# A change to a kernel

A Trainium2 kernel in Tile. Each change is traced through the code before it is run; then its result is given, and at the end why.

## The inputs

From the reference program:

~~~python
D_MODEL = 1024
BATCH = 1
SEQ = 2048
DEPTH = 1
DEC_BATCH = 1
DEC_SEQ = 32
PAST_LEN = 2048
CHUNK = 64
Q_BLOCK = 128
SB_HEADS = 8
SB_HEAD_DIM = 64
SB_WIDTH = SB_HEADS * SB_HEAD_DIM
SSM_HEADS = 8
SSM_HEAD_DIM = 64
SSM_WIDTH = SSM_HEADS * SSM_HEAD_DIM
SSM_GROUPS = 2
SSM_HEADS_PER_GROUP = SSM_HEADS // SSM_GROUPS
D_STATE = 128
CONV_WIDTH = 4
CONV_DIM = SSM_WIDTH + 2 * SSM_GROUPS * D_STATE
MIX_WIDTH = SB_WIDTH + SSM_WIDTH
D_FF = -(-8 * D_MODEL // (3 * 256)) * 256
N_MOD = 6
SPLITS = [SB_WIDTH, 2 * SB_WIDTH, 3 * SB_WIDTH, 3 * SB_WIDTH + SSM_WIDTH,
          3 * SB_WIDTH + SSM_WIDTH + CONV_DIM]
IN_DIM = 3 * SB_WIDTH + SSM_WIDTH + CONV_DIM + SSM_HEADS
EPS = 1e-6
kernel_name = "hybrid_stickbreak_ssd_adaln_stream_step"
~~~

The reference program's inputs, by name, type and shape:

~~~text
x_prompt: float32 [1, 2048, 1024]
x_sample: float32 [1, 32, 1024]
cache_k: float32 [1, 1, 2048, 8, 64]
cache_v: float32 [1, 1, 2048, 8, 64]
state_conv: float32 [1, 1, 3, 1024]
state_ssm: float32 [1, 1, 8, 64, 128]
c_prompt: float32 [1, 1024]
c_sample: float32 [1, 1024]
w_ada: float32 [1, 1024, 6144]
b_ada: float32 [1, 6144]
g_norm1: float32 [1, 1024]
w_in: float32 [1, 1024, 3080]
g_q: float32 [1, 64]
g_k: float32 [1, 64]
g_attn_out: float32 [1, 512]
conv_w: float32 [1, 4, 1024]
conv_b: float32 [1, 1024]
dt_bias: float32 [1, 8]
a_log: float32 [1, 8]
d_skip: float32 [1, 8]
g_ssm_out: float32 [1, 512]
w_out: float32 [1, 1024, 1024]
g_norm2: float32 [1, 1024]
w_gate: float32 [1, 1024, 2816]
w_up: float32 [1, 1024, 2816]
w_down: float32 [1, 2816, 1024]
~~~

## The kernel

This version passes the check below. Parts that the changes do not touch are left out, as marked.

~~~python
from contextlib import ExitStack
import concourse.bass as bass
import concourse.tile as tile
from concourse import mybir
from concourse.masks import make_identity
F32 = mybir.dt.float32
F32R = mybir.dt.float32r
AF = mybir.ActivationFunctionType
ALU = mybir.AluOpType
AX = mybir.AxisListType
PSUM = bass.MemoryType.PSUM
DRAM = bass.MemoryType.DRAM
P = 128
D = 1024
KB = 8
SEQ = 2048
DEC = 32
PAST = 2048
NT = SEQ + DEC
NH = 8
DFF = 2816
NQ = 4
SQ = 1
EPS = 1e-6
WP = 2112
BIG = -1e30
def body(tc, nc, I, O):
    V, A, G, PE = nc.vector, nc.scalar, nc.gpsimd, nc.tensor
    ctx = ExitStack()
    with ctx:
        cp = ctx.enter_context(tc.tile_pool(name="cp", bufs=1))
        dr = ctx.enter_context(tc.tile_pool(name="dr", bufs=1, space=DRAM))
        wp = ctx.enter_context(tc.tile_pool(name="wp", bufs=2))
        sm = ctx.enter_context(tc.tile_pool(name="sm", bufs=4))
        dpool = [None]
        rpool = [wp, 2]
        def dense_ps(name="d"):
            return dpool[0].tile([P, 512], F32, tag="d", name=name)
        def load(dst, src):
            nc.sync.dma_start(dst, src)
        def store(dst, src):
            nc.sync.dma_start(dst, src)
        def split(h, l, src, eng=None):
            A.activation(h, src, AF.Copy)
            (eng or V).tensor_tensor(l, src, h.bitcast(F32), op=ALU.subtract)
        wcfg = [[G], 0]
        def wsplit(h, l, src, n, engs):
            c = 0
            while c < n:
                e = n if n - c < 640 else c + 512
                wcfg[1] += 1
                split(h[:, c:e], l[:, c:e], src[:, c:e], engs[wcfg[1] % len(engs)])
                c = e
        def wtiles():
            r = rpool[0].tile([P, WP], F32, tag="wr", name="wr", bufs=rpool[1])
            h = wp.tile([P, WP], F32R, tag="wh", name="wh", bufs=3)
            l = wp.tile([P, WP], F32R, tag="wl", name="wl", bufs=3)
            return r, h, l
        def piece(parts, n, engs=None):
            r, h, l = wtiles()
            for view, src in parts:
                load(view(r), src)
            wsplit(h, l, r, n, engs or wcfg[0])
            return h, l
        class Pieces:
            def __init__(self, thunks, look=1):
                self.t, self.q, self.look = list(thunks), [], look
            def fill(self, n):
                while self.t and len(self.q) < n:
                    self.q.append(self.t.pop(0)())
            def get(self):
                self.fill(1)
                r = self.q.pop(0)
                self.fill(self.look)
                return r
        def opiece(k0, hf, g, pool=None):
            if pool is None:
                r, h, l = wtiles()
            else:
                r = rpool[0].tile([P, WP], F32, tag="wr", name="wr", bufs=rpool[1])
                h, l = (pool.tile([P, 2048], F32R, tag=t, name=t, bufs=1) for t in ("oh", "ol"))
# ... lines 82 to 88 left out
        def kpiece(w, c0, n=256, extra=None, engs=None):
            tot = n + (extra[1] - extra[0] if extra else 0)
            kv = lambda t: t[:, : KB * tot].rearrange("p (k c) -> p k c", k=KB)
            parts = [(lambda t: kv(t)[:, :, 0:n], w[:, c0:c0 + n].rearrange("(k p) c -> p k c", p=P))]
            if extra:
                parts.append((lambda t: kv(t)[:, :, n:tot], w[:, extra[0]:extra[1]].rearrange("(k p) c -> p k c", p=P)))
            h, l = piece(parts, KB * tot, engs)
            return kv(h), kv(l)
        def mm3(out, pairs):
            n = len(pairs)
            for i, (sh, sl, mh, ml) in enumerate(pairs):
                PE.matmul(out, lhsT=sh, rhs=mh, start=(i == 0), stop=False)
                PE.matmul(out, lhsT=sh, rhs=ml, start=False, stop=False)
                PE.matmul(out, lhsT=sl, rhs=mh, start=False, stop=(i == n - 1))
        def rstd(dst, src, scale, eps):
            w = src.shape[-1]
            p = src.shape[0]
            t = sm.tile([P, 8], F32, tag="rs", name="rs")
            V.tensor_scalar(t[:p, :w], src, scale, eps, op0=ALU.mult, op1=ALU.add)
            G.tensor_tensor(dst, t[:p, :w], mhalf[:p, :w], op=ALU.pow)
        ident = cp.tile([P, P], F32, name="ident")
        make_identity(nc, ident)
        mhalf = cp.tile([P, 8], F32, name="mhalf")
        G.memset(mhalf, -0.5)
        one1 = cp.tile([P, 1], F32, name="one1")
        G.memset(one1, 1.0)
        KT = dr.tile([2, 4, P, SEQ], F32, name="KT")
        QT = dr.tile([2, 4, P, SEQ], F32, name="QT")
        VS = dr.tile([SEQ, NH, 2, 64], F32, name="VS")
        KTs = dr.tile([PAST // P + 1, 2, 64, 4, 2, P], F32, name="KTs")
        QTs = dr.tile([2, 4, P, DEC], F32, name="QTs")
        VSs = dr.tile([PAST + DEC, NH, 2, 64], F32, name="VSs")
        mixT = dr.tile([2, 4, P, NT], F32, name="mixT")
        h2D = dr.tile([2, KB, P, NT], F32, name="h2D")
        x1D = dr.tile([NT, D], F32, name="x1D")
        accD = dr.tile([NQ, 8, 512], F32, name="accD")
        accDs = dr.tile([8, DEC], F32, name="accDs")
        modD = dr.tile([48, 2, P], F32, name="modD")
        oD = dr.tile([DEC, 512], F32, name="oD")
        cols = cp.tile([P, P], F32, name="cols")
        mods = cp.tile([P, 48, 2], F32, name="mods")
        A1 = cp.tile([P, KB, 2], F32, name="A1")
        A2 = cp.tile([P, KB, 2], F32, name="A2")
        rsS = cp.tile([P, 20], F32, name="rsS")
        gac, gsc = cols[:, 104:108], cols[:, 108:112]
        def zps(name="z"):
            return pz.tile([P, 512], F32, tag="z", name=name)
        def tps(name="t"):
            return pT.tile([P, 512], F32, tag="t", name=name)
        NA = 3
# ... lines 139 to 141 left out
        def scan_tiles(at_, na=NA):
            aT = [at_.tile([P, 2, 257], F32, tag="aT", name=f"aT{i}", bufs=na) for i in range(na)]
            d1 = [at_.tile([P, 2, 257], F32, tag="d1", name=f"d1_{i}", bufs=2) for i in range(2)]
            for t in aT + d1:
                G.memset(t, 0.0)
            return aT, d1
        def scan(at_, aT, z, n, dd, first, end, mask, ns=2):
# ... lines 149 to 151 left out
            b = at_.tile([P, 2, 256], F32, tag="b", name="b", bufs=nb)
# ... lines 153 to 164 left out
            Pt = at_.tile([P, 2, 257], F32, tag="P", name="Pt", bufs=2)
# ... lines 166 to 176 left out
        def sums(sq, hp, n):
            t = tps()
            nb = (n + P - 1) // P
            m = min(n, P)
            for b in range(nb):
                PE.matmul(t[:m, b:b + 1], lhsT=sq[:, b * P:b * P + m], rhs=one1, start=True, stop=True)
            V.tensor_copy(stat[:m, hp, :nb], t[:m, :nb])
        def attn(g, at_, pre):
# ... lines 185 to 187 left out
            def front(hd, kc):
                hp, r0 = hd // 2, (hd % 2) * 64
                if kc == top:
                    Q = at_.tile([P, 512], F32R, tag="Q", name="Q", bufs=2)
                    for i in range(2):
                        load(Q[i * 64:(i + 1) * 64].bitcast(F32), QT[i, hp, r0:r0 + 64, g * 512:(g + 1) * 512])
                    heads[hd] = [Q, po.tile([P, 512], F32, tag="o", name="o")]
                Q = heads[hd][0]
                K = at_.tile([P, 2, 256], F32R, tag="K", name="K", bufs=3)
# ... lines 197 to 199 left out
                Vt = at_.tile([P, 2, P], F32R, tag="V", name="Vt", bufs=3)
# ... lines 201 to 216 left out
            def back(hd, kc, ws, Vt):
# ... lines 218 to 221 left out
                for kb in (1, 0):
# ... lines 223 to 226 left out
                    hh = at_.tile([P, 512], F32R, tag="hh", name="hh", bufs=2)
                    ll = at_.tile([P, 512], F32R, tag="ll", name="ll", bufs=2)
# ... lines 229 to 237 left out
                if kc == 0:
                    hp = hd // 2
                    if hd % 2 == 0:
                        heads["a"] = at_.tile([P, 512], F32, tag="ao", name="ao", bufs=1)
                    ao = heads["a"]
                    tmp = at_.tile([P, 512], F32, tag="P", name="otmp", bufs=2)[0:64]
                    A.activation(tmp, o[64:128, :], AF.Copy)
                    V.tensor_tensor(ao[r0:r0 + 64, :], o[0:64, :], tmp, op=ALU.add)
                    if hd % 2 == 1:
# ... lines 247 to 249 left out
                        sq = at_.tile([P, 512], F32, tag="P", name="sq", bufs=2)
# ... lines 251 to 263 left out
        def attn_s(at_):
            aT, d1 = scan_tiles(at_, 2)
            Qz = []
            for hs in range(2):
                qz = at_.tile([P, 4, P], F32R, tag="qz", name="qz", bufs=2)
# ... lines 269 to 275 left out
            os_ = [po.tile([P, 512], F32, tag="o", name="os0"), zps("os1")]
            chunks = [(PAST, DEC)] + [(c * 256, 256) for c in range(7, -1, -1)]
            for ci, (c0, n) in enumerate(chunks):
                z = zps()
                zv = z.rearrange("p (a b) -> p a b", a=2)[:, :, :n]
                for hs in range(2):
                    Ks = at_.tile([P, 2, 4, 2, P], F32R, tag="Ks", name="Ks", bufs=2)
# ... lines 283 to 296 left out
                for kb, kn in kbs:
# ... lines 298 to 300 left out
                    hh = at_.tile([P, 256], F32R, tag="hh", name="hh", bufs=2)
                    ll = at_.tile([P, 256], F32R, tag="ll", name="ll", bufs=2)
                    split(hh[:kn, :256], ll[:kn, :256], t[:kn, :256])
                    Vs = at_.tile([P, D], F32R, tag="Vs", name="Vs", bufs=2)
# ... lines 305 to 310 left out
            for hs in range(2):
                for h4 in range(4):
                    tmp = at_.tile([P, 64], F32, tag="ot2", name="ot2", bufs=2)
# ... lines 314 to 319 left out
            ot = at_.tile([DEC, 512], F32, tag="P", name="ot", bufs=2)
# ... lines 321 to 326 left out
            sq = at_.tile([P, 4, DEC], F32, tag="P", name="sq", bufs=2)
# ... lines 328 to 332 left out
        def blocks(n):
            return [(b, b * P, min(P, n - b * P)) for b in range((n + P - 1) // P)]
        def gate_row(pool, m, hf, s, bufs):
            gr = pool.tile([P, 512], F32, tag="gr", name="gr", bufs=bufs)
            load(gr.rearrange("p (m c) -> p m c", m=4), modD[m + hf * 4:m + hf * 4 + 4, s].unsqueeze(0).to_broadcast([P, 4, P]))
            return gr
        def wssm(fs):
            W = [opiece(4, 0, gsc), opiece(4, 1, gsc, fs)]
            grs = [[gate_row(fs, 16, hf, s, 4) for s in range(2)] for hf in range(2)]
            for g in range(NQ + 1):
                t0, n, s = (g * 512, 512, 0) if g < NQ else (SEQ, DEC, 1)
                xsrc = I["x_prompt"][0, t0:t0 + n] if s == 0 else I["x_sample"][0]
                for b, c, m in blocks(n):
                    sH, sL = (fs.tile([P, 4, P], F32R, tag=x, name=x, bufs=3) for x in ("sH", "sL"))
                    for i, t in enumerate((sH, sL)):
                        load(t[:, :, :m].bitcast(F32), mixT[i, :, :, t0 + c:t0 + c + m].rearrange("k p t -> p k t"))
                    xt = fs.tile([P, D], F32, tag="xt", name="xt", bufs=3)
                    load(xt[:m], xsrc[c:c + m])
                    cc = g * 4 + b
                    for hf in range(2):
# ... lines 353 to 356 left out
                        x1 = fs.tile([P, 512], F32, tag="x1", name="x1", bufs=2)
# ... lines 358 to 361 left out
        class Wout:
            def __init__(self, g, at_, psum):
                self.g, self.at, self.psum = g, at_, psum
                self.t0, self.n, self.s = (g * 512, 512, 0) if g < NQ else (SEQ, DEC, 1)
                self.tb = blocks(self.n)
            def tile(self, tag, name, dt=F32):
                nb = {"K": 3, "b": 5, "Q": 2, "P": 2, "hh": 2, "ll": 2, "aT": NA}[tag] if self.g < NQ else 2
                w = 514 if tag == "aT" else 512
                return self.at.tile([P, w], dt, tag=tag, name=name, bufs=nb)[:, :512]
            def x1_load(self, i):
                b, c, m = self.tb[i % len(self.tb)]
                hf = i // len(self.tb)
                t = self.tile("K" if i < 3 and self.g < NQ else "b", "x1")
                load(t[:m], x1D[self.t0 + c:self.t0 + c + m, hf * 512:(hf + 1) * 512])
                self.x1[hf, b] = t
            def gate(self, hf):
                t = self.tile("Q", "gr")
                load(t.rearrange("p (m c) -> p m c", m=4), modD[16 + hf * 4:20 + hf * 4, self.s].unsqueeze(0).to_broadcast([P, 4, P]))
                self.gr.append(t)
            def pre(self):
                self.pf = Pieces([lambda hf=hf: opiece(0, hf, gac) for hf in range(2)])
                self.pf.fill(1)
                self.x1, self.gr = {}, []
                self.gate(0)
                if self.g < NQ:
                    for i in range(3):
                        self.x1_load(i)
            def norm2(self, b, c, m):
# ... lines 390 to 393 left out
                rs = sm.tile([P, 1], F32, tag="rsd", name="rsd")
                rstd(rs[:m], ss[:m, 0:1], 1.0 / D, EPS)
                xn = [self.tile("aT", "xn") for _ in range(2)]
# ... lines 397 to 400 left out
                for hf in range(2):
# ... lines 402 to 406 left out
                    hx = v4(self.tile("P", "hx"))
# ... lines 408 to 414 left out
                    hl = [v4(self.tile(x, "hl", F32R)) for x in ("hh", "ll")]
# ... lines 416 to 419 left out
            def run(self):
# ... lines 421 to 425 left out
                ra = sm.tile([P, 4], F32, tag="ra", name="ra", bufs=2)
                V.tensor_reduce(ra[:m0, :nb], stat[:m0, :, :nb].rearrange("p h b -> p b h"), axis=AX.X, op=ALU.add)
                rstd(ra[:m0, :nb], ra[:m0, :nb], 1.0 / 512, EPS)
                self.ss = {b: sm.tile([P, 2], F32, tag="s2", name="s2", bufs=8) for b, _, _ in tb}
                yield 3000
                lag = []
                for hf in range(2):
                    wh, wl = self.pf.get()
                    for b, c, m in tb:
                        ps = self.psum()
                        mm3(ps[:m], [(mH[:, k, c:c + m], mL[:, k, c:c + m], wh[:, k, :], wl[:, k, :]) for k in range(4)])
                        tm = self.tile("P", "tm")
# ... lines 438 to 449 left out
        NP_ = DFF // 256
        dv = lambda t: t[:, :2048].rearrange("p (b c) -> p b c", b=2)
        def down(i):
            h, l = piece([(dv, I["w_down"][0, i * 256:(i + 1) * 256].rearrange("(b p) c -> p b c", p=P))], 2048)
            return dv(h), dv(l)
        PW = Pieces([t for g in range(NQ) for i in range(NP_)
                     for t in (lambda i=i: kpiece(I["w_gate"][0], i * 256), lambda i=i: kpiece(I["w_up"][0], i * 256),
                               lambda i=i: down(i))])
        def load_h(g, fp, ex):
            hp, hw = (ex, 544) if g == NQ - 1 else (fp, 512)
            hT = [[hp.tile([P, hw], F32R, tag=f"h{i}{k}", name=f"h{i}{k}", bufs=1) for k in range(KB)] for i in range(2)]
            for k in range(KB):
                for i in range(2):
                    load(hT[i][k].bitcast(F32), h2D[i, k, :, g * 512:g * 512 + hw])
            return hT
        def ffn(g, fp, late, hT):
# ... lines 466 to 470 left out
            ya = fp.tile([P, 4, D], F32, tag="ya", name="ya", bufs=1)
            yas = ex.tile([DEC, D], F32, name="yas") if last else None
            acc = lambda b: ya[:, b, :] if b < 4 else yas
            grs = {}
            def act(sg, n0, n, aH, aL, sH, sL):
                e = min(n, 512 - n0)
                split(aH[:, n0:n0 + e], aL[:, n0:n0 + e], sg[:, :e])
                if e < n:
                    split(sH, sL, sg[:, e:n])
            def residual():
# ... lines 481 to 483 left out
                def fetch():
                    hf, (b, c, m, tt) = items[len(xl_)]
                    if b in (0, 4):
                        s = 1 if b == 4 else 0
                        grs[s, hf] = gate_row(ex if b == 4 else fp, 40, hf, s, 2)
                    xt = (ex or fp).tile([P, 512], F32, tag="xf", name="xf", bufs=nx)
                    load(xt[:m], x1D[tt:tt + m, hf * 512:(hf + 1) * 512])
                    xl_.append(xt)
# ... lines 492 to 502 left out
            def step(r):
                if r is not None:
                    next(r, None)
            nxt = None
            for pi in range(NP_):
# ... lines 508 to 512 left out
                for j in range(2):
                    cs_ = slice(j * P, (j + 1) * P)
                    aH = fp.tile([P, 512], F32R, tag="aH", name="aH", bufs=4)
                    aL = fp.tile([P, 512], F32R, tag="aL", name="aL", bufs=4)
                    sH, sL = (ex.tile([P, DEC], F32R, tag=x, name=x, bufs=4) for x in ("asH", "asL")) if last else (None, None)
                    for n0, n in halves:
                        pg = dense_ps("pg")
                        mm3(pg[:, :n], [(gh[:, k, cs_], gl[:, k, cs_], hT[0][k][:, n0:n0 + n], hT[1][k][:, n0:n0 + n]) for k in range(KB)])
                        sg = fp.tile([P, 512], F32, tag="sg", name="sg", bufs=2)
# ... lines 522 to 539 left out
                for b, c, m, tt in tbs:
                    for hf in range(2):
                        ps = dense_ps("py")
# ... lines 543 to 550 left out
                        else:
                            yt = fp.tile([P, 512], F32, tag="sg", name="yt", bufs=2)
# ... lines 553 to 557 left out
        def part(g, at_):
            abuf[0] = 5
            w = Wout(g, at_, zps)
            yield from attn(g, at_, w.pre)
            yield from w.run()
        def part_s():
            with tc.tile_pool(name="ats", bufs=1) as at_:
                abuf[0] = 2
                yield from attn_s(at_)
            with tc.tile_pool(name="wos", bufs=1) as wo:
                w = Wout(NQ, wo, zps)
                w.pre()
                yield from w.run()
        with ExitStack() as pa:
            ap = pa.enter_context(tc.tile_pool(name="ap", bufs=2))
            pr_ = ExitStack()
            rp = pr_.enter_context(tc.tile_pool(name="rp", bufs=1, side="right"))
            pm = pr_.enter_context(tc.tile_pool(name="pm", bufs=6, space=PSUM, side="right"))
            dpool[0] = ctx.enter_context(tc.tile_pool(name="pdA", bufs=2, space=PSUM))
            def mps(name="m"):
                return pm.tile([P, 512], F32, tag="m", name=name)
            kp = pa.enter_context(tc.tile_pool(name="kp", bufs=1))
            def load_a(dst, src):
                nc.scalar.dma_start(dst, src)
            rows = ap.tile([P, P], F32, tag="rows", name="rows", bufs=1)
            rowc = kp.tile([16, P], F32, name="rowc")
# ... lines 584 to 587 left out
            colc = kp.tile([P, 16], F32, name="colc")
# ... lines 589 to 591 left out
            cs = sm.tile([P, 16], F32, tag="cs", name="cs", bufs=1)
# ... lines 593 to 595 left out
            cpk = ap.tile([P, KB, 4], F32R, name="cpk", bufs=1)
            A.activation(cpk[:, :, 0:2], csv, AF.Copy)
            V.tensor_tensor(cpk[:, :, 2:4], csv, cpk[:, :, 0:2].bitcast(F32), op=ALU.subtract)
            sel = ap.tile([4, 2], F32, name="sel", bufs=1)
            V.tensor_tensor(sel, ident[0:4, 0:2], ident[0:4, 2:4], op=ALU.add)
            aeng = [V, G]
            def columns():
                r0 = 0
                for n, k in (("b_ada", 48), ("g_norm1", 8), ("g_norm2", 8), ("conv_w", 32), ("conv_b", 8),
                             ("g_attn_out", 4), ("g_ssm_out", 4)):
                    src = I[n]
                    src = src[0].rearrange("a (b c) -> (a b) c", c=P) if len(src.shape) == 3 else src[0].rearrange("(b c) -> b c", c=P)
                    load_a(rows[r0:r0 + k, :], src)
                    r0 += k
                pt = mps()
                PE.transpose(pt[:, :112], rows[:112], ident[:112, :112])
                V.tensor_copy(cols[:, :112], pt[:, :112])
            def ada(m0, m1):
                late = []
                def finish(b, mr):
                    pc = mps("adac")
                    for j in range(2):
                        PE.matmul(pc[:, j * 2:j * 2 + 2], lhsT=mr[:, j * P:(j + 1) * P], rhs=sel, start=True, stop=True)
                    V.tensor_tensor(mods[:, b:b + 2, :], pc[:, 0:4].rearrange("p (m s) -> p m s", s=2),
                                    cols[:, b:b + 2].unsqueeze(2).to_broadcast([P, 2, 2]), op=ALU.add)
                for b in range(m0, m1, 2):
# ... lines 622 to 630 left out
                    mr = ap.tile([4, 256], F32, tag="mr", name="mr", bufs=3)
# ... lines 632 to 636 left out
            def amod(dst, m, g):
                V.scalar_tensor_tensor(dst, mods[:, m:m + 8, :], 1.0, g.unsqueeze(2).to_broadcast([P, KB, 2]),
                                       op0=ALU.add, op1=ALU.mult)
            S0 = rp.tile([P, 512], F32, name="S0", bufs=1)
            Ss = rp.tile([P, 512], F32, name="Ss", bufs=1)
            def setup_state():
                r3 = ap.tile([P, D], F32, tag="t4", name="r3", bufs=4)
# ... lines 644 to 648 left out
                st = ap.tile([P, 4, P], F32, tag="t4", name="st", bufs=4)
# ... lines 650 to 655 left out
            def cache_prep():
                def get(b):
                    ct = ap.tile([P, 512], F32, tag="t2", name="ck", bufs=4)
                    load(ct, I["cache_k"][0, 0, b * P:(b + 1) * P].rearrange("t h d -> t (h d)"))
                    vt = ap.tile([P, 512], F32, tag="t2", name="cv", bufs=4)
                    load(vt, I["cache_v"][0, 0, b * P:(b + 1) * P].rearrange("t h d -> t (h d)"))
                    return ct, vt
                nxt = get(0)
                yield 2000
                for b in range(16):
                    ct, vt = nxt
                    ps = mps()
                    for j in range(4):
                        PE.transpose(ps[:, j * P:(j + 1) * P], ct[:, j * P:(j + 1) * P], ident)
                    hl = ap.tile([P, 4, 2, P], F32R, tag="t4", name="khl", bufs=4)
                    split(hl[:, :, 0, :], hl[:, :, 1, :], ps.rearrange("p (h t) -> p h t", h=4))
                    vhl = ap.tile([P, 8, 2, 64], F32R, tag="t4", name="vhl", bufs=4)
                    split(vhl[:, :, 0, :], vhl[:, :, 1, :], vt.rearrange("p (h d) -> p h d", h=8))
                    if b < 15:
                        nxt = get(b + 1)
                    hv = hl.bitcast(F32).rearrange("p (s h) a t -> p s h (a t)", s=2)
                    for j in range(2):
                        for hs in range(2):
                            store(KTs[b, hs].rearrange("d (h j) a t -> j d h (a t)", j=2)[j], hv[j * 64:(j + 1) * 64, hs])
                    store(VSs[b * P:(b + 1) * P].rearrange("t h a d -> t (h a d)"),
                          vhl.bitcast(F32).rearrange("p h a d -> p (h a d)"))
                    yield 4000
            xq = {}
            def xblocks(q):
                bl = [(I["x_prompt"][0, q * 512 + b * P:q * 512 + (b + 1) * P], P, 0, b * P) for b in range(4)]
                if q == SQ:
                    bl.append((I["x_sample"][0], DEC, 1, 512))
                return bl
            xl = {}
            def load_x(q, i):
                src, m, s, c = xblocks(q)[i]
                xt = ap.tile([P, D], F32, tag="x", name="xt", bufs=3)
                load(xt[:m], src)
                xl[q, i] = xt
            def norm_x(q, i):
                if (q, i) not in xl:
                    load_x(q, i)
                xt = xl.pop((q, i))
                m = xblocks(q)[i][1]
                ss = sm.tile([P, 1], F32, tag="ss", name="ss")
                jk = ap.tile([P, D], mybir.dt.bfloat16, tag="t2", name="jk", bufs=4)
                A.activation(jk[:m], xt[:m], AF.Square, accum_out=ss[:m])
                rs = sm.tile([P, 1], F32, tag="rsd", name="rsd")
                rstd(rs[:m], ss[:m], 1.0 / D, EPS)
                V.tensor_scalar(xt[:m], xt[:m], rs[:m], None, op0=ALU.mult)
                xq[q, i] = xt
            def make_h(q, hH, hL):
                bl = xblocks(q)
                for i, (src, m, s, c) in enumerate(bl):
# ... lines 710 to 714 left out
                    for hf in range(2):
# ... lines 716 to 720 left out
                        hx = ap.tile([P, 4, P], F32, tag="t2", name="hx", bufs=4)
# ... lines 722 to 732 left out
            def tok_mm(hH, hL, c, m, wh, wl, n):
                ps = dense_ps()
                mm3(ps[:m, :n], [(hH[:, k, c:c + m], hL[:, k, c:c + m], wh[:, k, :], wl[:, k, :]) for k in range(KB)])
                return ps
            klag = []
            def flip():
# ... lines 739 to 747 left out
                if b == 3:
                    for j in range(2):
                        hl = ap.tile([P, 2, 512], F32R, tag="t4", name="qhl", bufs=4)
                        split(hl[:, 0], hl[:, 1], st["p"][j])
                        store(TT[:, pi * 2 + j, :, t0:t0 + 512].rearrange("a p t -> p a t"), hl.bitcast(F32))
                if b == 4:
                    hs = ap.tile([P, 2, 2 * DEC], F32R, tag="qhs", name="qhs", bufs=2)
# ... lines 755 to 763 left out
            def proj(q, hH, hL, xc, zs, dtr, part):
# ... lines 765 to 768 left out
                for pi in range(4) if part == "x" else ():
# ... lines 770 to 772 left out
                    for j in range(2):
                        blk = pi * 2 + j
                        raw = ap.tile([P, 515], F32, tag="t2", name="raw", bufs=4)
                        rawS = ap.tile([P, 35], F32, tag="rawS", name="rawS", bufs=2) if last else None
                        V.tensor_copy(raw[:, 0:3], carry[:, blk, :])
                        for n0, n in halves:
                            ps = dense_ps()
# ... lines 780 to 793 left out
                        for rw, n, dst in todo:
                            acc = ap.tile([P, 512], F32, tag="t2", name="acc", bufs=4)
                            sg = ap.tile([P, 512], F32, tag="t2", name="sg", bufs=4)
                            A.activation(acc[:, :n], rw[:, 0:n], AF.Identity, scale=cwc[:, blk:blk + 1], bias=cbc[:, blk:blk + 1])
                            for i in range(1, 4):
                                V.scalar_tensor_tensor(acc[:, :n], rw[:, i:i + n], cwc[:, i * 8 + blk:i * 8 + blk + 1], acc[:, :n],
                                                       op0=ALU.mult, op1=ALU.add)
                            A.activation(sg[:, :n], acc[:, :n], AF.Sigmoid)
                            V.tensor_tensor(dst, acc[:, :n], sg[:, :n], op=ALU.mult)
                for pi in range(2) if part == "z" else ():
                    wh, wl = PF.get()
                    n = 264 if pi == 0 else 256
                    for b, c, m in tbs:
                        ps = tok_mm(hH, hL, c, m, wh, wl, n)
                        sg = ap.tile([P, 512], F32, tag="t2", name="sg", bufs=4)
                        A.activation(sg[:m, :256], ps[:m, :256], AF.Sigmoid)
                        V.tensor_tensor(zs[:m, b, pi * 256:(pi + 1) * 256], ps[:m, :256], sg[:m, :256], op=ALU.mult)
                        if pi == 0:
                            V.tensor_copy(dtr[:m, b, :], ps[:m, 256:264])
# ... lines 813 to 815 left out
                for c0, gr, TT, TTs, outs in {"k": ((512, gk, KT, KTs, (O["k_prompt"], O["k_sample"])),),
                                              "q": ((0, gq, QT, QTs, None),)}.get(part, ()):
                    for pi in range(2):
                        wh, wl = PF.get()
                        kst = {"out": (TT, TTs, pi, t0)}
                        for b, c, m in tbs:
                            ps = tok_mm(hH, hL, c, m, wh, wl, 256)
                            sq = ap.tile([P, 256], F32, tag="sq", name="sq", bufs=2)
                            kn = ap.tile([P, 256], F32, tag="kn", name="kn", bufs=4)
# ... lines 825 to 828 left out
                            s4 = sm.tile([P, 4], F32, tag="s4", name="s4")
                            V.tensor_reduce(s4[:m], sq[:m].rearrange("p (h d) -> p h d", h=4), axis=AX.X, op=ALU.add)
                            r4 = sm.tile([P, 4], F32, tag="r4", name="r4")
# ... lines 832 to 840 left out
                for pi in range(2) if part == "v" else ():
                    wh, wl = PF.get()
                    for b, c, m in tbs:
# ... lines 844 to 846 left out
                        kn = ap.tile([P, 256], F32, tag="kn", name="vn", bufs=4)
                        A.activation(kn[:m], ps[:m, :256], AF.Copy)
                        vhl = ap.tile([P, 4, 2, 64], F32R, tag="t4", name="vhl", bufs=4)
# ... lines 850 to 859 left out
            def ssd(q, xc, zs, dtr, S, Sx):
# ... lines 861 to 863 left out
                def tl(nm, w=40):
                    return rp.tile([P, w], F32, tag=nm, name=nm, bufs=1)
# ... lines 866 to 888 left out
                ac = rp.tile([P, 3, 40], F32, tag="ac", name="ac", bufs=1)
                acm = rp.tile([P, 40], F32, tag="acm", name="acm", bufs=1)
# ... lines 891 to 897 left out
                at = rp.tile([8, 512], F32, tag="at", name="at", bufs=1)
                V.tensor_copy(at, psT[0:8, :])
                store(accD[q], at)
                if last:
                    psS = mps()
                    PE.matmul(psS[0:8, 0:DEC], lhsT=dA[0:32, 32:40], rhs=tri[0:32, 0:32], start=True, stop=True)
                    ats = rp.tile([8, DEC], F32, tag="ats", name="ats", bufs=1)
                    V.tensor_copy(ats, psS[0:8, 0:DEC])
                    store(accDs, ats)
                    Es = rp.tile([DEC, 8, DEC], F32, tag="Es", name="Es", bufs=1)
                    load(Es.rearrange("p j t -> p (j t)"), accDs.rearrange("j t -> (j t)").unsqueeze(0).to_broadcast([DEC, 256]))
                yield 2000
                if last:
                    for j in range(8):
                        e = Es[:, j, :]
                        V.scalar_tensor_tensor(e, e, acm[0:32, 32 + j:33 + j], mneg[0:32, 0:32], op0=ALU.subtract, op1=ALU.add)
                A.activation(ac[:, :, :n8], ac[:, :, :n8], AF.Exp)
                if last:
                    A.activation(Es, Es, AF.Exp)
                def decay(c2):
                    E = rp.tile([P, 8, 256], F32, tag="E", name="E", bufs=1)
                    load(E, accD[q][:, c2 * 256:(c2 + 1) * 256].unsqueeze(0).to_broadcast([P, 8, 256]))
                    for c in range(2):
                        for j in range(8):
                            e = E[:, j, c * P:(c + 1) * P]
                            k = (c2 * 2 + c) * 8 + j
                            V.scalar_tensor_tensor(e, e, acm[:, k:k + 1], mneg, op0=ALU.subtract, op1=ALU.add)
                    A.activation(E.rearrange("p j t -> p (j t)"), E.rearrange("p j t -> p (j t)"), AF.Exp)
                    return E
                ch = [(c, c * P, P, "S", c) for c in range(4)]
                if last:
                    ch.append((4, 512, DEC, "Ss", 4))
                E = None
                for c, o, m, tg, ci in ch:
                    if c in (0, 2):
                        E = decay(c // 2)
# ... lines 934 to 938 left out
                    px = mps("px")
# ... lines 940 to 948 left out
                    xdt = rp.tile([P, 512], F32, tag="ts", name="xdt", bufs=4)
                    V.tensor_tensor(r8(xdt[:m]), r8(px[:m]), b64(dt[:m, col]), op=ALU.mult)
                    xd = rp.tile([P, 512], F32, tag="ts", name="xd", bufs=4)
                    V.tensor_tensor(r8(xd[:m]), r8(px[:m]), b64(dskip[:m]), op=ALU.mult)
                    xw = rp.tile([P, 512], F32, tag="ts", name="xw", bufs=4)
                    G.tensor_tensor(r8(xw[:m]), r8(xdt[:m]), b64(ac[:m, 1, col]), op=ALU.mult)
                    bt = rp.tile([P, 256], F32, tag="bt", name="bt", bufs=2)
                    A.activation(bt[:m], pb[:m, 0:256], AF.Copy)
                    M = ap.tile([P, 8, P], F32, tag="t4", name="M", bufs=4)
                    for g in range(2):
# ... lines 959 to 970 left out
                    Sn = St
                    V.tensor_tensor(r8(Sn), r8(St), ac[:, 2, col].unsqueeze(2).to_broadcast([P, 8, 64]), op=ALU.mult)
                    V.tensor_tensor(Sn, pst, Sn, op=ALU.add)
                    y = rp.tile([P, 512], F32, tag="ts", name="y", bufs=4)
                    V.tensor_tensor(r8(y[:m]), r8(pyo[:m]), b64(ac[:m, 0, col]), op=ALU.mult)
                    V.tensor_tensor(y[:m], pyd[:m], y[:m], op=ALU.add)
                    V.tensor_tensor(y[:m], y[:m], xd[:m], op=ALU.add)
                    V.tensor_tensor(y[:m], y[:m], zs[:m, ci, :], op=ALU.mult)
                    ss = sm.tile([P, 1], F32, tag="ss", name="ss")
                    A.activation(xd[:m], y[:m], AF.Square, accum_out=ss[:m])
                    cc = 16 if c == 4 else q * 4 + c
                    rstd(rsS[:m, cc:cc + 1], ss[:m], 1.0 / 512, EPS)
# ... lines 983 to 987 left out
                    hl = ap.tile([P, 2, 4, P], F32R, tag="t4", name="yhl", bufs=4)
# ... lines 989 to 994 left out
            def ssm_out(St, dst):
                ps = mps()
                for b in range(4):
                    PE.transpose(ps[:, b * P:(b + 1) * P], St[:, b * P:(b + 1) * P], ident)
                so = ap.tile([P, 512], F32, tag="t2", name="so", bufs=4)
                A.activation(so, ps, AF.Copy)
                store(dst[0, 0].rearrange("(b j) p n -> (j p) b n", j=2), so.rearrange("p (b n) -> p b n", b=4))
            def conv_out(ct, dst):
                for hf in range(2):
                    ps = mps()
                    for k in range(4):
                        PE.transpose(ps[0:3, k * P:(k + 1) * P], ct[:, hf * 4 + k, :], ident)
                    so = ap.tile([P, 512], F32, tag="t2", name="co", bufs=4)
                    A.activation(so[0:3], ps[0:3], AF.Copy)
                    store(dst[0, 0][:, hf * 512:(hf + 1) * 512], so[0:3])
            def run_all(g):
                for _ in g:
                    pass
            with tc.tile_pool(name="su", bufs=3) as su:
# ... lines 1014 to 1017 left out
            ones = kp.tile([P, P], F32, name="ones")
            G.memset(ones, 1.0)
            tri = kp.tile([P, P], F32, name="tri")
            G.memset(tri, 1.0)
            G.affine_select(out=tri, in_=tri, pattern=[[1, P]], compare_op=ALU.is_ge, fill=0.0, base=0, channel_multiplier=-1)
            mneg = kp.tile([P, P], F32, name="mneg")
            G.memset(mneg, 0.0)
            G.affine_select(out=mneg, in_=mneg, pattern=[[1, P]], compare_op=ALU.is_ge, fill=BIG, base=0, channel_multiplier=-1)
            gq = kp.tile([P, 64], F32, name="gq")
            gk = kp.tile([P, 64], F32, name="gk")
# ... lines 1028 to 1030 left out
            hrow = kp.tile([P, 3, 8], F32, name="hrow")
# ... lines 1032 to 1036 left out
            carry = kp.tile([P, KB, 3], F32, name="carry")
            G.memset(carry, 0.0)
            sconv = kp.tile([P, KB, 3], F32, name="sconv")
            hp_ = pa.enter_context(tc.tile_pool(name="hp", bufs=1))
            hH = hp_.tile([P, KB, 544], F32R, name="hH", bufs=1)
            hL = hp_.tile([P, KB, 544], F32R, name="hL", bufs=1)
            xc = rp.tile([P, KB, 544], F32, name="xc", bufs=1)
            zs = rp.tile([P, 5, 512], F32, name="zs", bufs=1)
            dtr = rp.tile([P, 5, 8], F32, name="dtr", bufs=1)
# ... lines 1046 to 1050 left out
            def ssd_q(q):
                st["S"], st["Sx"] = yield from ssd(q, xc, zs, dtr, st["S"], st["Sx"])
            def chain(*gs):
                for g in gs:
                    yield from g
            def pr(q, parts):
                for p in parts:
                    yield from proj(q, hH, hL, xc, zs, dtr, p)
# ... lines 1059 to 1062 left out
            PF = Pieces([t for q in range(NQ) for p in "".join(seq[q]) for t in order[p]])
# ... lines 1064 to 1079 left out
            mrT = ap.tile([P, P], F32, tag="rows", name="mrT", bufs=1)
# ... lines 1081 to 1085 left out
            conv_out(sconv, O["conv_sample"])
            pr_.close()
            px_ = ctx.enter_context(ExitStack())
            pz, pT, po = (px_.enter_context(tc.tile_pool(name=n, bufs=2, space=PSUM, side="right")) for n in ("pz", "pT", "po"))
            pa0 = ExitStack()
            at0 = pa0.enter_context(tc.tile_pool(name="at0", bufs=1, side="right"))
            a0 = attn(0, at0, lambda: None)
            merge2(pr(q, "v"), a0, 0.25, fin=False)
        with ExitStack() as pb_:
            mp = pb_.enter_context(tc.tile_pool(name="mp", bufs=1))
            mH = mp.tile([P, 4, 512], F32R, name="mH")
            mL = mp.tile([P, 4, 512], F32R, name="mL")
            stat = mp.tile([P, 4, 4], F32, name="stat")
            w0 = Wout(0, at0, dense_ps)
            with tc.tile_pool(name="fs", bufs=1) as fs:
                merge2(a0, wssm(fs), 1.6)
            px1 = ExitStack()
            at1 = px1.enter_context(tc.tile_pool(name="at1", bufs=1))
# ... lines 1104 to 1107 left out
            fp = pb_.enter_context(tc.tile_pool(name="fp", bufs=1, side="right"))
            late = {}
            def streamA():
# ... lines 1111 to 1114 left out
                for g in (2, 3):
                    with tc.tile_pool(name=f"at{g}", bufs=1) as at_:
                        yield from part(g, at_)
                    if g < 3:
                        yield ("done", g)
                px_.close()
                late["ex"] = pb_.enter_context(tc.tile_pool(name="ex", bufs=1))
                dpool[0] = pb_.enter_context(tc.tile_pool(name="pdF", bufs=6, space=PSUM))
                yield ("done", 3)
            def streamF():
                hT = load_h(0, fp, None)
                for g in range(NQ):
                    hT = yield from ffn(g, fp, late, hT)
            merge(streamA(), streamF(), 1.6)
def merge2(main, side, ratio, fin=True):
    debt = 0.0
    for c in main:
        debt += c * ratio
        while side is not None and debt > 0:
            try:
                debt -= max(next(side), 1)
            except StopIteration:
                side = None
    if side is not None and fin:
        for _ in side:
            pass
# ... lines 1141 to 1165 left out
_INS = ["x_prompt", "x_sample", "cache_k", "cache_v", "state_conv", "state_ssm", "c_prompt", "c_sample",
        "w_ada", "b_ada", "g_norm1", "w_in", "g_q", "g_k", "g_attn_out", "conv_w", "conv_b",
        "dt_bias", "a_log", "d_skip", "g_ssm_out", "w_out", "g_norm2", "w_gate", "w_up", "w_down"]
_OUTS = [("y_prompt", (1, SEQ, D)), ("y_sample", (1, DEC, D)),
# ... lines 1170 to 1173 left out
def kernel(**inputs):
# ... lines 1175 to 1179 left out
    for n in _INS:
        a = np.ascontiguousarray(inputs[n])
        arrays[f"in_{n}"] = a
        I[n] = nc.dram_tensor(f"in_{n}", a.shape, mybir.dt.from_np(a.dtype), kind="ExternalInput").ap()
    for n, shape in _OUTS:
        O[n] = nc.dram_tensor(f"out_{n}", shape, F32, kind="ExternalOutput").ap()
# ... lines 1186 to 1190 left out
~~~

## The check

Each version is built for the chip and then run in the instruction-level simulator with its race detector on. The run must end, and the outputs must be finite and agree with the reference within bounds. A version can fail by a data race, a semaphore race, a deadlock, NaN or inf, wrong values, a read of memory that it has not written, or a refusal by the build. The simulator fills memory that was never written with NaN and refuses most reads of bytes that still belong to an earlier tile. Tile gives a tile its slot at its first write; tiles of one tag take their slots in the order in which the code first writes them, while other ready work may be reordered; a deadlock over slots is found when the kernel is built.

## Change 1, to the kernel above

~~~diff
--- before.py
+++ after.py
@@ -23,7 +23,6 @@
 SQ = 1
 EPS = 1e-6
 WP = 2112
-BIG = -1e30
 def body(tc, nc, I, O):
     V, A, G, PE = nc.vector, nc.scalar, nc.gpsimd, nc.tensor
     ctx = ExitStack()
@@ -572,8 +571,8 @@
             ap = pa.enter_context(tc.tile_pool(name="ap", bufs=2))
             pr_ = ExitStack()
             rp = pr_.enter_context(tc.tile_pool(name="rp", bufs=1, side="right"))
-            pm = pr_.enter_context(tc.tile_pool(name="pm", bufs=6, space=PSUM, side="right"))
-            dpool[0] = ctx.enter_context(tc.tile_pool(name="pdA", bufs=2, space=PSUM))
+            pm = pr_.enter_context(tc.tile_pool(name="pm", bufs=5, space=PSUM, side="right"))
+            dpool[0] = ctx.enter_context(tc.tile_pool(name="pdA", bufs=3, space=PSUM))
             def mps(name="m"):
                 return pm.tile([P, 512], F32, tag="m", name=name)
             kp = pa.enter_context(tc.tile_pool(name="kp", bufs=1))
@@ -655,9 +654,9 @@
                 G.memset(S0, 0.0)
             def cache_prep():
                 def get(b):
-                    ct = ap.tile([P, 512], F32, tag="t2", name="ck", bufs=4)
+                    ct = ap.tile([P, 512], F32, tag="t2", name="ck", bufs=5)
                     load(ct, I["cache_k"][0, 0, b * P:(b + 1) * P].rearrange("t h d -> t (h d)"))
-                    vt = ap.tile([P, 512], F32, tag="t2", name="cv", bufs=4)
+                    vt = ap.tile([P, 512], F32, tag="t2", name="cv", bufs=5)
                     load(vt, I["cache_v"][0, 0, b * P:(b + 1) * P].rearrange("t h d -> t (h d)"))
                     return ct, vt
                 nxt = get(0)
@@ -698,7 +697,7 @@
                 xt = xl.pop((q, i))
                 m = xblocks(q)[i][1]
                 ss = sm.tile([P, 1], F32, tag="ss", name="ss")
-                jk = ap.tile([P, D], mybir.dt.bfloat16, tag="t2", name="jk", bufs=4)
+                jk = ap.tile([P, D], mybir.dt.bfloat16, tag="t2", name="jk", bufs=5)
                 A.activation(jk[:m], xt[:m], AF.Square, accum_out=ss[:m])
                 rs = sm.tile([P, 1], F32, tag="rsd", name="rsd")
                 rstd(rs[:m], ss[:m], 1.0 / D, EPS)
@@ -718,7 +717,7 @@
                         for k in range(4):
                             cc = (hf * 4 + k) * P
                             PE.transpose(pv[:, k, :], xn[:m, cc:cc + P], ident[:m, :m])
-                        hx = ap.tile([P, 4, P], F32, tag="t2", name="hx", bufs=4)
+                        hx = ap.tile([P, 4, P], F32, tag="t2", name="hx", bufs=5)
                         ksl = slice(hf * 4, hf * 4 + 4)
                         Bm = mods[:, 0:8, :]
                         if hf == 0:
@@ -772,7 +771,7 @@
                         load_x(q + 1, pi - 1)
                     for j in range(2):
                         blk = pi * 2 + j
-                        raw = ap.tile([P, 515], F32, tag="t2", name="raw", bufs=4)
+                        raw = ap.tile([P, 515], F32, tag="t2", name="raw", bufs=5)
                         rawS = ap.tile([P, 35], F32, tag="rawS", name="rawS", bufs=2) if last else None
                         V.tensor_copy(raw[:, 0:3], carry[:, blk, :])
                         for n0, n in halves:
@@ -792,8 +791,8 @@
                             G.tensor_copy(sconv[:, blk, :], rawS[:, 32:35])
                             todo.append((rawS, 32, xc[:, blk, 512:544]))
                         for rw, n, dst in todo:
-                            acc = ap.tile([P, 512], F32, tag="t2", name="acc", bufs=4)
-                            sg = ap.tile([P, 512], F32, tag="t2", name="sg", bufs=4)
+                            acc = ap.tile([P, 512], F32, tag="t2", name="acc", bufs=5)
+                            sg = ap.tile([P, 512], F32, tag="t2", name="sg", bufs=5)
                             A.activation(acc[:, :n], rw[:, 0:n], AF.Identity, scale=cwc[:, blk:blk + 1], bias=cbc[:, blk:blk + 1])
                             for i in range(1, 4):
                                 V.scalar_tensor_tensor(acc[:, :n], rw[:, i:i + n], cwc[:, i * 8 + blk:i * 8 + blk + 1], acc[:, :n],
@@ -805,7 +804,7 @@
                     n = 264 if pi == 0 else 256
                     for b, c, m in tbs:
                         ps = tok_mm(hH, hL, c, m, wh, wl, n)
-                        sg = ap.tile([P, 512], F32, tag="t2", name="sg", bufs=4)
+                        sg = ap.tile([P, 512], F32, tag="t2", name="sg", bufs=5)
                         A.activation(sg[:m, :256], ps[:m, :256], AF.Sigmoid)
                         V.tensor_tensor(zs[:m, b, pi * 256:(pi + 1) * 256], ps[:m, :256], sg[:m, :256], op=ALU.mult)
                         if pi == 0:
@@ -907,22 +906,19 @@
                     Es = rp.tile([DEC, 8, DEC], F32, tag="Es", name="Es", bufs=1)
                     load(Es.rearrange("p j t -> p (j t)"), accDs.rearrange("j t -> (j t)").unsqueeze(0).to_broadcast([DEC, 256]))
                 yield 2000
+                A.activation(ac[:, :, :n8], ac[:, :, :n8], AF.Exp)
+                V.tensor_scalar(acm[:, :n8], acm[:, :n8], -1.0, None, op0=ALU.mult)
+                def causal(e, k, m):
+                    for j in range(8):
+                        A.activation(e[:, j, :], e[:, j, :], AF.Exp, bias=acm[:m, k + j:k + j + 1])
+                    G.affine_select(out=e, in_=e, pattern=[[0, 8], [1, m]], compare_op=ALU.is_ge, fill=0.0, base=0, channel_multiplier=-1)
                 if last:
-                    for j in range(8):
-                        e = Es[:, j, :]
-                        V.scalar_tensor_tensor(e, e, acm[0:32, 32 + j:33 + j], mneg[0:32, 0:32], op0=ALU.subtract, op1=ALU.add)
-                A.activation(ac[:, :, :n8], ac[:, :, :n8], AF.Exp)
-                if last:
-                    A.activation(Es, Es, AF.Exp)
+                    causal(Es, 32, DEC)
                 def decay(c2):
                     E = rp.tile([P, 8, 256], F32, tag="E", name="E", bufs=1)
                     load(E, accD[q][:, c2 * 256:(c2 + 1) * 256].unsqueeze(0).to_broadcast([P, 8, 256]))
                     for c in range(2):
-                        for j in range(8):
-                            e = E[:, j, c * P:(c + 1) * P]
-                            k = (c2 * 2 + c) * 8 + j
-                            V.scalar_tensor_tensor(e, e, acm[:, k:k + 1], mneg, op0=ALU.subtract, op1=ALU.add)
-                    A.activation(E.rearrange("p j t -> p (j t)"), E.rearrange("p j t -> p (j t)"), AF.Exp)
+                        causal(E[:, :, c * P:(c + 1) * P], (c2 * 2 + c) * 8, P)
                     return E
                 ch = [(c, c * P, P, "S", c) for c in range(4)]
                 if last:
@@ -946,11 +942,12 @@
                         PE.matmul(pb[:m, 256 + g * P:256 + g * P + m], lhsT=xc[:, 4 + g, o:o + m], rhs=xc[:, 6 + g, o:o + m],
                                   start=True, stop=True)
                     yield 1200
-                    xdt = rp.tile([P, 512], F32, tag="ts", name="xdt", bufs=4)
+                    xdt = rp.tile([P, 512], F32, tag="ts", name="xdt", bufs=3)
                     V.tensor_tensor(r8(xdt[:m]), r8(px[:m]), b64(dt[:m, col]), op=ALU.mult)
-                    xd = rp.tile([P, 512], F32, tag="ts", name="xd", bufs=4)
-                    V.tensor_tensor(r8(xd[:m]), r8(px[:m]), b64(dskip[:m]), op=ALU.mult)
-                    xw = rp.tile([P, 512], F32, tag="ts", name="xw", bufs=4)
+                    xd = rp.tile([P, 512], F32, tag="ts", name="xd", bufs=3)
+                    A.activation(xd[:m], px[:m], AF.Copy)
+                    G.tensor_tensor(r8(xd[:m]), r8(xd[:m]), b64(dskip[:m]), op=ALU.mult)
+                    xw = rp.tile([P, 512], F32, tag="ts", name="xw", bufs=3)
                     G.tensor_tensor(r8(xw[:m]), r8(xdt[:m]), b64(ac[:m, 1, col]), op=ALU.mult)
                     bt = rp.tile([P, 256], F32, tag="bt", name="bt", bufs=2)
                     A.activation(bt[:m], pb[:m, 0:256], AF.Copy)
@@ -971,10 +968,10 @@
                     Sn = St
                     V.tensor_tensor(r8(Sn), r8(St), ac[:, 2, col].unsqueeze(2).to_broadcast([P, 8, 64]), op=ALU.mult)
                     V.tensor_tensor(Sn, pst, Sn, op=ALU.add)
-                    y = rp.tile([P, 512], F32, tag="ts", name="y", bufs=4)
+                    y = rp.tile([P, 512], F32, tag="ts", name="y", bufs=3)
                     V.tensor_tensor(r8(y[:m]), r8(pyo[:m]), b64(ac[:m, 0, col]), op=ALU.mult)
                     V.tensor_tensor(y[:m], pyd[:m], y[:m], op=ALU.add)
-                    V.tensor_tensor(y[:m], y[:m], xd[:m], op=ALU.add)
+                    G.tensor_tensor(y[:m], y[:m], xd[:m], op=ALU.add)
                     V.tensor_tensor(y[:m], y[:m], zs[:m, ci, :], op=ALU.mult)
                     ss = sm.tile([P, 1], F32, tag="ss", name="ss")
                     A.activation(xd[:m], y[:m], AF.Square, accum_out=ss[:m])
@@ -996,7 +993,7 @@
                 ps = mps()
                 for b in range(4):
                     PE.transpose(ps[:, b * P:(b + 1) * P], St[:, b * P:(b + 1) * P], ident)
-                so = ap.tile([P, 512], F32, tag="t2", name="so", bufs=4)
+                so = ap.tile([P, 512], F32, tag="t2", name="so", bufs=5)
                 A.activation(so, ps, AF.Copy)
                 store(dst[0, 0].rearrange("(b j) p n -> (j p) b n", j=2), so.rearrange("p (b n) -> p b n", b=4))
             def conv_out(ct, dst):
@@ -1004,7 +1001,7 @@
                     ps = mps()
                     for k in range(4):
                         PE.transpose(ps[0:3, k * P:(k + 1) * P], ct[:, hf * 4 + k, :], ident)
-                    so = ap.tile([P, 512], F32, tag="t2", name="co", bufs=4)
+                    so = ap.tile([P, 512], F32, tag="t2", name="co", bufs=5)
                     A.activation(so[0:3], ps[0:3], AF.Copy)
                     store(dst[0, 0][:, hf * 512:(hf + 1) * 512], so[0:3])
             def run_all(g):
@@ -1020,9 +1017,6 @@
             tri = kp.tile([P, P], F32, name="tri")
             G.memset(tri, 1.0)
             G.affine_select(out=tri, in_=tri, pattern=[[1, P]], compare_op=ALU.is_ge, fill=0.0, base=0, channel_multiplier=-1)
-            mneg = kp.tile([P, P], F32, name="mneg")
-            G.memset(mneg, 0.0)
-            G.affine_select(out=mneg, in_=mneg, pattern=[[1, P]], compare_op=ALU.is_ge, fill=BIG, base=0, channel_multiplier=-1)
             gq = kp.tile([P, 64], F32, name="gq")
             gk = kp.tile([P, 64], F32, name="gk")
             load_a(gq, I["g_q"].to_broadcast([P, 64]))
@@ -1086,7 +1080,7 @@
             conv_out(sconv, O["conv_sample"])
             pr_.close()
             px_ = ctx.enter_context(ExitStack())
-            pz, pT, po = (px_.enter_context(tc.tile_pool(name=n, bufs=2, space=PSUM, side="right")) for n in ("pz", "pT", "po"))
+            pz, pT, po = (px_.enter_context(tc.tile_pool(name=n, bufs=b_, space=PSUM, side="right")) for n, b_ in (("pz", 2), ("pT", 2), ("po", 1)))
             pa0 = ExitStack()
             at0 = pa0.enter_context(tc.tile_pool(name="at0", bufs=1, side="right"))
             a0 = attn(0, at0, lambda: None)
@@ -1119,7 +1113,7 @@
                         yield ("done", g)
                 px_.close()
                 late["ex"] = pb_.enter_context(tc.tile_pool(name="ex", bufs=1))
-                dpool[0] = pb_.enter_context(tc.tile_pool(name="pdF", bufs=6, space=PSUM))
+                dpool[0] = pb_.enter_context(tc.tile_pool(name="pdF", bufs=5, space=PSUM))
                 yield ("done", 3)
             def streamF():
                 hT = load_h(0, fp, None)
~~~

### Trace

1. Hunks in order.
 - `BIG` is removed.
 - PSUM pool `pm` goes 6→5 and `pdA` goes 2→3.
 - Tag `t2` goes to `bufs=5` at `ck`, `cv`, `jk`, `hx`, `raw`, `acc`, `sg` (twice), `so` and `co`.
 - In `ssd`, `acm[:, :n8]` is negated in place. `causal` runs eight Exp activations with a bias, then one `affine_select`. It is used on `Es` and on the halves of `E`, and the mask add is gone.
 - Tag `ts` goes 4→3.
 - `xd` becomes a ScalarE copy of `px` and a GpSimd multiply. The `y + xd` add moves to GpSimd.
 - `mneg` is removed.
 - `po` goes 2→1 and `pdF` goes 6→5.

2. PSUM banks. Each tile is `[P, 512]` F32, which is 2048 bytes, or one bank of eight.
 - First phase: `pm` 5 + `pdA` 3 = 8.
 - `pdA` is entered on `ctx`, so it stays open. After `pr_.close()`: 3 + `pz` 2 + `pT` 2 + `po` 1 = 8.
 - After `px_.close()`: 3 + `pdF` 5 = 8.

 All three phases fit exactly.

3. Does one `po` slot block `attn`? `front` calls `po.tile(...)` at `kc == top`, but the slot is taken at the first write. No printed line of `front` writes `o`; the printed uses are in `back`, which ends at `kc == 0` with `A.activation(tmp, o[64:128, :], ...)` and the add of `o[0:64, :]`.
 - If the heads run one after another, head 0's `o` is last read in `back(0, 0)`, and head 1's `o` is first written in `back(1, top)`, which is later code. The matmul waits for two reads that depend only on earlier code, and the same holds for heads 6 and 7.
 - Two heads accumulating at once would deadlock. The head loop is left out. The printed state favours sequence: `ao` has one buffer per head pair, and `Q` has two for the lookahead in `front`.
 - `attn_s` takes `os0` from `po` and `os1` from `zps`, so it needs one `po` slot. The printed `part` calls in `streamA` follow one another, and `Wout` is given `zps` or `dense_ps`, never `po`.

 No circular wait shows.

4. Does `ts` with three slots hang? Chunk 0 writes `xdt`, `xd`, `xw` and then `y`.
 - `y` needs the slot of `xdt` or of `xw`. `xdt` is read by the `xw` multiply and, by its role, by the matmul behind `pyd`. Those unseen lines come before `V.tensor_tensor(r8(y[:m]), r8(pyo[:m]), ...)`, since the lines from `Sn = St` to there are printed. So `xdt` is finished in code order.
 - Chunk 1's `xdt`, `xd` and `xw` need the slots that chunk 0's tiles free; the last printed use of chunk 0's `xd` is the Square activation writing `xd[:m]`. Chunk 0's `xw` feeds the state update before `y`. Chunk 0's `y` ends in its normalise and transpose lines, before chunk 1 begins.
 - The sample chunk (c=4) uses the same three slots with m=32.

 Every wait points to earlier code.

5. Do five `pm` banks suffice? The printed lines of a chunk name `px`, `pb`, `pst`, `pyo` and `pyd`, five in all. `px` now ends at the ScalarE copy, and `pb` at `bt` and the `M` loop. Tiles opened afterwards reuse those banks. `flip` may hold `st["p"]` (two tiles) while `ssd` is suspended. Then 2 + `px` + `pb` = 4 at `yield 1200`, and 2 + `pyd` + `pyo` + `pst` = 5 if `pb` has been finished. The inner lines of `flip` and `ssd` are left out, so this is tight but shows no excess.

6. Is `causal` the same function? The old form was exp(e − acm + mneg). The new form is Exp with bias −acm, and the Trainium skill gives ACTIVATE as func(scale·in + bias) with a per-partition pointer bias. The pattern `[[0, 8], [1, m]]` with multiplier −1 gives t − p, kept where ≥ 0, which is the removed mask's condition. For `E`, m=128 and k takes 0, 8, 16 and 24. For `Es`, m=32 and k=32, so bias columns 32..39 are used. Shapes agree: `[128, 8, 128]` and `[32, 8, 32]`. All operands of the select are in SBUF, which GpSimd may touch.

7. Overflow: for t < p, e − acm is positive, because the cumulative decay falls. Over 128 steps it may exceed about 88, so Exp can give inf in the masked triangle. The next instruction on those bytes is `affine_select` with `fill=0.0`, a selection and not a product, so inf is replaced and never becomes inf·0. `M` reads `E` only after `decay` returns. The drawn `a_log` and `dt_bias` are not printed. The stated requirement is finite outputs, and no reader but the `affine_select` itself takes the masked bytes before they are filled. A risk remains if a passing inf is itself flagged.

8. Who writes `acm[:, :n8]`? The removed readers took columns 0..31 on 128 partitions, and columns 32..39 only on partitions 0..31. On the pass with `last` set the new negation reads columns 32..39 on all 128 partitions. The writer lies in left-out lines. The printed neighbour `A.activation(ac[:, :, :n8], ...)` already covers `ac` on 128 partitions, so full-height preparation is plausible, but it is not shown. The negation runs once per `ssd` call on a freshly taken `acm`, before both uses, so the sign does not flip twice. The Exp on `ac` touches a separate tile.

9. Engine moves. `A.activation(xd[:m], px[:m], AF.Copy)` reads PSUM on ScalarE, which is legal. The GpSimd multiply has `xd` and `dskip` in SBUF, and the GpSimd add has `y` and `xd`. `pyd` and `pyo` stay on VectorE. Crossing engines is a tracked dependency that Tile orders.

10. Space. `t2` grows by one slot of 515·4 = 2060 bytes before padding. `ts` gives back 2048 and `mneg` 512, so the first phase does not grow. Once `rp` is closed, `ap` with `kp` is about 1.5 KiB larger beside `at0`. That total cannot be formed from the printed lines, and the growth is small. Every printed `t2` site carries 5. The removed names `BIG` and `mneg` have no remaining printed use.

11. Weighing: no certain fault was found. The riskiest new access is the exponential of the unmasked triangle, closed by the `affine_select` that overwrites it before `M` reads it. Next come the full-height `acm` read and the single `po` slot. A pass is forecast, with moderate confidence.

Verdict before the run: it passes the check (chance of passing: 66 in 100).

### Result

The version produced NaN or inf.

~~~text
NonfiniteError: dt.float32@E_2825_set+1024:[[2048, 128], [1, 128]]_acted has 1832 nonfinite elements, 11.181640625%
~~~

## Trying a fix

Step 7's flagged inf: offset 1024 in `E`'s 2048-element rows is `j` = 4, `c` = 0, and the 1832 of 16384 nonfinite elements fit early-`t`, late-`p` pairs below the diagonal. The repair masks before Exp; one edit in `causal` also serves `Es`.

~~~diff
--- before.py
+++ after.py
@@ -910,7 +910,7 @@
                 V.tensor_scalar(acm[:, :n8], acm[:, :n8], -1.0, None, op0=ALU.mult)
                 def causal(e, k, m):
+                    G.affine_select(out=e, in_=e, pattern=[[0, 8], [1, m]], compare_op=ALU.is_ge, fill=-1e30, base=0, channel_multiplier=-1)
                     for j in range(8):
                         A.activation(e[:, j, :], e[:, j, :], AF.Exp, bias=acm[:m, k + j:k + j + 1])
-                    G.affine_select(out=e, in_=e, pattern=[[0, 8], [1, m]], compare_op=ALU.is_ge, fill=0.0, base=0, channel_multiplier=-1)
                 if last:
                     causal(Es, 32, DEC)
~~~

Masked elements hold -1e30 before the bias is added, so Exp gives 0 there, as with the removed mask. Kept elements have a nonpositive argument. No slot or byte is added. The first fault may have hidden the full-height read of `acm` columns 32..39 on the pass with `last` set; this rests on left-out lines, so a pass is likely but not certain. Chance of passing: 80 in 100.

The patched version passed the check.

The run confirms that masking before Exp clears the error; the patched version was not run on a chip. The patch cures the fault: no masked exponent can overflow in `E` or in `Es`. It gives up only the select-after-Exp order; the per-head bias, the in-place negation of `acm` and the removal of `mneg` stay. The forecast's remaining risk, which rested on left-out lines, did not show in this run.

## Why change 1 failed

The deciding rule is the simulator's, that the activation's own result must be finite: the simulator rejects the activation's output before the fill runs. That comes from the message. That the nonfinite values are overflows in the masked triangle is inferred from the unmasked exponent, since the lines and inputs that set its size are not printed; the passing patch, which masks exactly those elements first, bears it out. Before the change, `mneg` put `BIG` into the exponent ahead of `AF.Exp`, so every masked element became 0.

On a chip, likely only the checker objects. ScalarE would write the inf, and the code overwrites those bytes with 0 before `M` reads `E`. This is not run.

The trace in hindsight. Step 7 went wrong. It found the overflow ("Exp can give inf in the masked triangle") and the bound of about 88, then closed it with "`affine_select` with `fill=0.0`, a selection and not a product". That answers whether inf reaches `M`, not whether the checker stops at the producing activation. It leaned on "The stated requirement is finite outputs", though the check also lists "NaN or inf" among the faults that fail a version, without limiting it to the outputs. Its own last sentence named the risk of a flagged inf, and step 11 still counted the place as closed.

The removed code gave the hint: `V.scalar_tensor_tensor(e, e, acm[:, k:k + 1], mneg, op0=ALU.subtract, op1=ALU.add)` stood before `AF.Exp`. Step 6 compared the two forms only as final functions, not their intermediate values.

Step 8's full-height `acm` negation and step 3's single `po` slot are untouched by the repair, and the patched version, which has both, passed.

To carry over. When a change moves a causal mask from before an exponential to after it, bound the exponent over the masked region too: the simulator can reject the activation's inf even if the next instruction overwrites it.
